# A change to a kernel

A Trainium2 kernel in raw Bass. Each change is traced through the code before it is run; then its result is given, and at the end why.

## The inputs

From the reference program:

~~~python
D_MODEL = 1024
BATCH = 1
SEQ = 512
DEPTH = 2
CTX_LEN = 256
GRID_W = 64
HEAD_DIM = 64
N_HEADS_A = (D_MODEL // 2) // HEAD_DIM
N_KV_A = N_HEADS_A // 4
GQA_GROUP = N_HEADS_A // N_KV_A
WINDOW = 128
BLOCK = 128
BAND = BLOCK + 2 * WINDOW
CONV_CH = D_MODEL // 4
CONV_W = 3
DIFF_DIM = 32
N_HEADS_C = (D_MODEL // 4) // (2 * DIFF_DIM)
N_EXPERTS = 16
EXPERT_FF = D_MODEL
CAPACITY_FACTOR = 2
ROPE_THETA = 10000.0
EPS = 1e-6
NEG_INF = -1e30
A_Q = N_HEADS_A * HEAD_DIM
A_KV = N_KV_A * HEAD_DIM
C_QK = N_HEADS_C * 2 * DIFF_DIM
C_V = N_HEADS_C * 2 * DIFF_DIM
PROJ_SPLITS = (A_Q, A_KV, A_KV, CONV_CH, CONV_CH, CONV_CH, C_QK, C_QK, C_V)
PROJ_DIM = A_Q + 2 * A_KV + 3 * CONV_CH + 2 * C_QK + C_V
MIX_DIM = A_Q + CONV_CH + C_V
kernel_name = 'hybrid_parallel_heads_ec_moe_dit'
_drawn_inputs = setup_inputs
def setup_inputs(seed: int = 0) -> dict:
    key = jax.random.key(seed)
    ks = jax.random.split(key, 20)
    D = D_MODEL
    f32 = jnp.float32
    def nrm(k, shape, s):
        return jax.random.normal(k, shape, f32) * s
    return {
        'x': nrm(ks[0], (BATCH, SEQ, D), 1.0),
        'c': nrm(ks[1], (BATCH, D), 1.0),
        'ctx': nrm(ks[2], (BATCH, CTX_LEN, D), 1.0),
        'c_ctx': nrm(ks[3], (D,), 1.0),
        'w_ada': nrm(ks[4], (DEPTH, D, 6 * D), 0.5 * D ** -0.5),
        'b_ada': nrm(ks[5], (DEPTH, 6 * D), 0.02),
        'norm1': 1.0 + nrm(ks[6], (DEPTH, D), 0.02),
        'norm2': 1.0 + nrm(ks[7], (DEPTH, D), 0.02),
        'w_in': nrm(ks[8], (DEPTH, D, PROJ_DIM), D ** -0.5),
        'w_out': nrm(ks[9], (DEPTH, MIX_DIM, D), MIX_DIM ** -0.5),
        'attn_sink': nrm(ks[10], (DEPTH, N_HEADS_A), 0.5),
        'conv_w': nrm(ks[11], (DEPTH, CONV_W, CONV_CH), CONV_W ** -0.5),
        'diff_lambda': nrm(ks[12], (DEPTH, 4, DIFF_DIM), 0.1),
        'diff_subln': 1.0 + nrm(ks[13], (DEPTH, 2 * DIFF_DIM), 0.02),
        'router': nrm(ks[14], (DEPTH, D, N_EXPERTS), D ** -0.5),
        'w_gate': nrm(ks[15], (DEPTH, N_EXPERTS, D, EXPERT_FF), D ** -0.5),
        'w_up': nrm(ks[16], (DEPTH, N_EXPERTS, D, EXPERT_FF), D ** -0.5),
        'w_down': nrm(ks[17], (DEPTH, N_EXPERTS, EXPERT_FF, D), EXPERT_FF ** -0.5),
        'norm_final': 1.0 + nrm(ks[18], (D,), 0.02),
    }
def setup_inputs(seed=0):
    import zlib
    import numpy as np
    out = dict(_drawn_inputs(seed))
    spreads = {}
    factors = {'norm1': 5.367,
     'norm2': 6.235,
     'attn_sink': 8.0,
     'diff_subln': 190.915,
     'norm_final': 23.819,
     'diff_lambda': 2.739}
    for name, (base, spread) in spreads.items():
        noise = np.random.default_rng([zlib.crc32(name.encode()), seed]).standard_normal(out[name].shape)
        drawn = base * np.exp(spread * noise) if base else spread * noise
        out[name] = __import__('jax').numpy.asarray(drawn.astype(out[name].dtype))
    for name, factor in factors.items():
        out[name] = (out[name] * factor).astype(out[name].dtype)
    return out
~~~

## The kernel

This version passes the check below. Parts that the changes do not touch are left out, as marked.

~~~python
import math
from contextlib import ExitStack
import numpy as np
import concourse.bass as bass
from concourse import mybir
F32 = mybir.dt.float32
F32R = mybir.dt.float32r
BF16 = mybir.dt.bfloat16
U32 = mybir.dt.uint32
ALU = mybir.AluOpType
ACT = mybir.ActivationFunctionType
AX_X = mybir.AxisListType.X
P = 128
GRID_W = 64
ROPE_THETA = 10000.0
EPS = 1e-6
MASKED = -1e30
RING = 12
SLOT = 2048
HEAD = 64
DIFF = 32
CAPACITY_FACTOR = 2
CONV_W = 3
def rope_tables(seq):
    pos = np.arange(seq)
    parts = []
# ... lines 27 to 38 left out
def build_program(nc, x, c, ctx, c_ctx, w_ada, b_ada, norm1, norm2, w_in, w_out, attn_sink, conv_w,
                  diff_lambda, diff_subln, router, w_gate, w_up, w_down, norm_final, rope, out):
    DEPTH, D, PROJ = w_in.shape
    SEQ, CTX = x.shape[1], ctx.shape[1]
    NX, NC = SEQ // P, CTX // P
    NB = NX + NC
    T = NB * P
    KD = D // P
    NE = router.shape[2]
    F = w_gate.shape[3]
    KF = F // P
    CAPX, CAPC = CAPACITY_FACTOR * SEQ // NE, CAPACITY_FACTOR * CTX // NE
    CAP = CAPX + CAPC
    HW = attn_sink.shape[1]
    NKV = HW // 4
    PAIRS = HW // 2
    HD = conv_w.shape[2] // (2 * DIFF)
    NG = 2 * HD
    assert (D, F, KD, NX, NC, NE, HW, HD, PROJ) == (1024, 1024, 8, 4, 2, 16, 8, 4, 2304)
    assert (CAPX, CAPC) == (64, 32)
    UNITS_E = 12
    es = ExitStack()
    def sb(name, shape, dt=F32):
        return es.enter_context(nc.sbuf_tensor(name, shape, dt))
    def sem(name):
        return es.enter_context(nc.semaphore(name))
    res = nc.dram_tensor("residual", (T, D), F32, kind="Internal").ap()
    xnd = nc.dram_tensor("normed_rows", (T, D), F32, kind="Internal").ap()
# ... lines 67 to 69 left out
    BIG = 7680
    def area(off, *dims):
        n = int(np.prod(dims))
        ap = arena[:, off:off + n]
        if len(dims) == 2:
            ap = ap.rearrange("p (a b) -> p a b", a=dims[0])
        return ap
    hT = area(0, 8, T)
    PT = [area(4 * T, 6, P), area(5 * T, 6, P)]
# ... lines 79 to 85 left out
    WK = BIG + 14592
# ... lines 87 to 92 left out
    PADX, PADC = SEQ + 2, CTX + 2
# ... lines 94 to 104 left out
    xsf = area(BIG + 11264, 8, CAP)
    sg = area(BIG + 12032, F)
    hrow = area(BIG + 13056, F)
    yg = area(BIG + 14080, D)
# ... lines 109 to 112 left out
    def part(name, off, *shape):
        return nc.alloc_sbuf_tensor_at(name, [P, *shape], F32R, offset=arena_at + 4 * off)
    DEPTH_SPLIT = 3
    whi = [part(f"whi{n}", SLOT * n, 2, D) for n in range(DEPTH_SPLIT)]
    wlo = [part(f"wlo{n}", SLOT * (DEPTH_SPLIT + n), 2, D) for n in range(DEPTH_SPLIT)]
    xhi = [part(f"xhi{n}", BIG + 5120 + 8 * CAP * n, 8, CAP) for n in range(2)]
    xlo = [part(f"xlo{n}", BIG + 5120 + 8 * CAP * (2 + n), 8, CAP) for n in range(2)]
# ... lines 120 to 133 left out
    mod = sb("mod", [P, DEPTH, 48, 2])
    acol = sb("acol", [P, DEPTH, 2, KD, 2])
# ... lines 136 to 151 left out
    gT = sb("gT", [CAP, NE])
    iT = sb("iT", [CAP, NE], U32)
    gcur = sb("gcur", [CAP, 1])
# ... lines 155 to 157 left out
    psum = es.enter_context(nc.psum_tensor("psum", [P, 4096], F32))
    def bank(b, n=512, off=0):
        return psum[:, b * 512 + off:b * 512 + off + n]
    units = []
    where = {}
    def plan(key, srcs):
        where[key] = len(units)
        units.extend(srcs)
    def ada_units(l, g):
        v = w_ada[l].rearrange("(h k p) n -> h p k n", p=P, k=4)
        return [(v[h, :, :, g * 512:(g + 1) * 512], 4) for h in range(2)]
    def win_units(l):
        v = w_in[l].rearrange("(k p) n -> p k n", p=P)
        order = [0, 1, 2, 6, 7, 8, 3, 5, 4]
        return [(v[:, :, 256 * j:256 * j + 256], 8) for j in order]
    def wout_units(l):
        v = w_out[l].rearrange("(h k p) n -> h p k n", p=P, k=2)
        return [(v[h], 2) for h in range(4)]
    ADA_REST = [(0, g) for g in range(4, 12)] + [(l, g) for l in range(1, DEPTH) for g in range(12)]
# ... lines 177 to 187 left out
    def slot(n, k):
        return ring[:, n % RING, :].rearrange("p (k m) -> p k m", k=k)
    def arrive(e, n):
        e.wait_ge(landed[n % RING], 16 * (n // RING + 1))
# ... lines 192 to 212 left out
    def dlink(e, ins):
        chains["d"] += 1
        ins.then_inc(dch, 1)
        e.wait_ge(dch, chains["d"])
    def alink(e, ins):
        chains["a"] += 1
        ins.then_inc(ach, 1)
        e.wait_ge(ach, chains["a"])
    def plink(e, ins):
        chains["p"] += 1
        ins.then_inc(pch, 1)
        e.wait_ge(pch, chains["p"])
    def nq(l):
        return NB if l < DEPTH - 1 else NX
# ... lines 227 to 251 left out
    ATT = [attention(l) for l in range(DEPTH)]
# ... lines 253 to 271 left out
    SIGNALS = [signals(l) for l in range(DEPTH)]
    stage_sem = {name: sem(name) for name in SIGNALS[0]}
    class Layer:
        def __init__(self, l):
            self.base = {name: sum(SIGNALS[j][name] for j in range(l)) for name in stage_sem}
        def __getitem__(self, name):
            return stage_sem[name]
        def __call__(self, name, value):
            return stage_sem[name], value + self.base[name]
    LS = [Layer(l) for l in range(DEPTH)]
# ... lines 282 to 284 left out
    ADA_AT = {1 + every * n: n for n in range(len(ADA_REST))}
    def mixc(k):
        return convo[:, k - 4, :] if k in (4, 5) else hT[:, k, :]
    def item_of(l, u):
        return ATT[l][1][u].item
    def toks(b):
        return slice(b * P, (b + 1) * P)
    def stream(b):
        return 0 if b < NX else 1
    def lam_init(l):
        return 0.8 - 0.6 * math.exp(-0.3 * l)
    def done_a(l, t):
        return LS[l]("pa", t + 1) if t < NB - 1 else (free, where[("win", l)] + 3)
    def done_b(l, t):
        return LS[l]("pb", t + 1) if t < NB - 1 else (free, where[("win", l)] + 6)
    def done_c(l, j):
        return LS[l]("pc", j // 2 + 1) if j % 2 == 0 else (free, where[("win", l)] + 7 + j // 2)
    def done_o(l, t):
        return LS[l]("po", t + 1) if t < nq(l) - 1 else (free, where[("wout", l)] + 4)
    GATE0, UP, GATE, DOWN, DOWN_LAST = 0, 4, 8, 12, 8
    PAIR_LOOPS = (NE - 2) // 2
    def unit_no(l, e, m):
        return e * UNITS_E + (where[("exp", l)] + m)
    def body_experts(eng):
        yield 0, 0
        with eng.Fori(0, PAIR_LOOPS) as i:
            yield i * 2 + 1, 1
            yield i * 2 + 2, 0
    def column(t, e):
        return t[:, e:e + 1] if isinstance(e, int) else t[:, bass.ds(e, 1)]
    ada_order = [(0, g) for g in range(4)] + ADA_REST
    block = es.enter_context(nc.Block())
    @block.sync
    def _(sp):
        def load(n):
            if n >= RING:
                sp.wait_ge(free, n - RING + 1)
            src, k = units[n]
            sp.dma_start(slot(n, k), src).then_inc(landed[n % RING], 16)
        n = 0
        for l in range(DEPTH):
            base = where[("exp", l)]
            while n < base:
                load(n)
                n += 1
            wv = [w[l].rearrange("e (h k p) f -> e h p k f", p=P, k=2) for w in (w_gate, w_up, w_down)]
            def load_matrix(which, expert, e, m0):
                for q in range(4):
                    m = base + m0 + q
                    sp.wait_ge(free, unit_no(l, e, m0 + q) + (1 - RING))
                    src = wv[which][expert, q] if isinstance(expert, int) else wv[which][bass.ds(expert, 1), q]
                    sp.dma_start(slot(m, 2), src).then_inc(landed[m % RING], 16)
            load_matrix(0, 0, 0, GATE0)
            for e, _ in body_experts(sp):
                load_matrix(1, e, e, UP)
                load_matrix(0, e + 1, e, GATE)
                load_matrix(2, e, e, DOWN)
            load_matrix(1, NE - 1, NE - 1, UP)
            load_matrix(2, NE - 1, NE - 1, DOWN_LAST)
            n = base + UNITS_E * NE
    @block.gpsimd
    def _(pool):
# ... lines 347 to 366 left out
        for l in range(DEPTH):
            L = LS[l]
            def rows(b):
                if l == 0:
                    return x[0, toks(b), :] if b < NX else ctx[0, (b - NX) * P:(b - NX + 1) * P, :]
                return res[toks(b), :]
# ... lines 373 to 401 left out
            def gather():
                pool.indirect_dma_start(out=xg[0:n_tok, :], out_offset=None, in_=xnd,
                                        in_offset=bass.IndirectOffsetOnAxis(ap=gidx[0:n_tok, 0:1], axis=0)
                                        ).then_inc(L["gat"], 16)
            gather()
            pool.wait_ge(*L("gat", 16))
            pool.wait_ge(*L("xt", 1))
            plink(pool, pool.tensor_copy(gidx[0:n_tok, :], iT[0:n_tok, 1:2]))
            gather()
            pool.sem_inc(L["yf"], 1)
            def idle(n):
                return pool.tensor_tensor(perch[:, n, :], perch[:, 3, :], perch[:, 3, :], ALU.add)
            def add_rows():
                pool.indirect_dma_start(out=res, out_offset=bass.IndirectOffsetOnAxis(ap=sidx[0:n_tok, 0:1], axis=0),
                                        in_=yg[0:n_tok, :], in_offset=None, compute_op=ALU.add
                                        ).then_inc(L["sc"], 16)
            with pool.Fori(0, NE - 2) as e:
                pool.wait_ge(*L("gat", e * 16 + 32))
                pool.wait_ge(*L("xt", e + 2))
                pool.tensor_copy(gidx[0:n_tok, :], iT[0:n_tok, bass.ds(e + 2, 1)]).then_inc(L["gi"], 1)
                pool.wait_ge(*L("gi", e * 2 + 1))
                idle(0)
                gather()
                pool.wait_ge(*L("yg", e + 1))
                pool.tensor_copy(sidx[0:n_tok, :], iT[0:n_tok, bass.ds(e, 1)]).then_inc(L["gi"], 1)
                pool.wait_ge(*L("gi", e * 2 + 2))
# ... lines 428 to 431 left out
            for e in (NE - 2, NE - 1):
                pool.wait_ge(*L("yg", e + 1))
                plink(pool, pool.tensor_copy(sidx[0:n_tok, :], iT[0:n_tok, e:e + 1]))
                add_rows()
                pool.wait_ge(*L("sc", e * 16 + 16))
                idle(2).then_inc(L["yf"], 1)
        pool.wait_ge(*LS[DEPTH - 1]("sc", 16 * NE))
        pool.dma_start(g1row[0], norm_final.rearrange("(a n) -> a n", a=1).broadcast_to([P, D])).then_inc(s_nf, 16)
        for t in range(3):
            pool.dma_start(o_x[t], res[toks(t), :]).then_inc(f_in[t % 3], 16)
# ... lines 442 to 449 left out
    def _(act):
# ... lines 451 to 470 left out
        for l in range(DEPTH):
            L = LS[l]
            for i in range(NB + 2):
                if i < NB:
# ... lines 475 to 481 left out
                    for k in range(4, 8):
                        ins = act.activation(hT[:, k, toks(t)], bank(1, P, (k - 4) * P), ACT.Identity,
                                             bias=mod[:, l, k, s:s + 1], scale=acol[:, l, 0, k, s:s + 1])
                    ins.then_inc(L["ha"], 1)
                if 1 <= i <= NB:
# ... lines 487 to 507 left out
            for i in range(NB + 1):
                if i < NB:
# ... lines 510 to 517 left out
                    act_last.then_inc(L["vdc"], 1)
                if i >= 1 and i - 1 < nq(l):
                    t = i - 1
                    act.wait_ge(*L("tb", t + 1))
# ... lines 522 to 531 left out
            for i in range(len(us) + 2):
                if i < len(us):
# ... lines 534 to 537 left out
                    act.activation(prob[i % 4][:, 0:u.width], bank(2 * (i % 2), u.width), ACT.Exp,
                                   bias=smx[:, 0, i % 8:i % 8 + 1], accum_out=smx[:, 1, i % 8:i % 8 + 1]
                                   ).then_inc(L["exp"], 1)
                if i >= 2 and us[i - 2].item.last == i - 2:
                    it = us[i - 2].item
                    act.wait_ge(*L("T", it.m + 1))
# ... lines 544 to 558 left out
            for i in range(nq(l) + 1):
# ... lines 560 to 568 left out
                if i >= 1:
                    t, s = i - 1, stream(i - 1)
                    act.wait_ge(*L("ot", t + 1))
                    if t >= 2:
                        act.wait_ge(*L("lg", t - 1))
                    for k in range(4, 8):
                        ins = act.activation(o_h[t % 2][:, k, :], bank(5, P, (k - 4) * P), ACT.Identity,
                                             bias=mod[:, l, 24 + k, s:s + 1], scale=acol[:, l, 1, k, s:s + 1])
                    ins.then_inc(L["oa"], 1)
                if i < nq(l):
                    t = i
                    act.wait_ge(*L("orc", t + 1))
                    act.activation(o_n[t % 2], o_x[t % 3], ACT.Copy, scale=stat[:, 2, t:t + 1]).then_inc(L["oxn"], 1)
            act.wait_ge(*L("asub", 1))
            act.activation(aff[:, 0:nq(l), :], aff[:, 0:nq(l), :], ACT.Exp).then_inc(L["aexp"], 1)
            def high(e, m0, *quarters):
                for q in quarters:
                    m = base + m0 + q
                    act.wait_ge(landed[m % RING], e * 16 + 16 * (m // RING + 1))
                    act.wait_ge(*L("used", e * UNITS_E + (m0 + q + 1)))
                    act.activation(whi[(m0 + q) % DEPTH_SPLIT][:], slot(m, 2), ACT.Copy).then_inc(L["hi"], 1)
            def silu(e, value):
                act.wait_ge(*L("used", value + DEPTH_SPLIT))
                act.activation(sg[0:CAP, :], psum[0:CAP, 1024:2048], ACT.Silu).then_inc(L["silu"], 1)
            def high_h(e):
                act.wait_ge(*L("th", e + 1))
                act.activation(hhi[:], psum[:, 0:1024].rearrange("p (f m) -> p f m", f=8)[:, :, 0:CAP], ACT.Copy
                               ).then_inc(L["hh"], 1)
            base = where[("exp", l)]
            high(0, GATE0, 0, 1, 2, 3)
            for e, _ in body_experts(act):
                high(e, UP, 0)
                silu(e, e * UNITS_E + UP if isinstance(e, int) and e == 0 else e * UNITS_E + (GATE + 4 - UNITS_E))
                high(e, UP, 1, 2, 3)
                high(e, GATE, 0, 1, 2, 3)
                high(e, DOWN, 0, 1, 2)
                high_h(e)
                high(e, DOWN, 3)
            e = NE - 1
            high(e, UP, 0)
            silu(e, e * UNITS_E + (GATE + 4 - UNITS_E))
            high(e, UP, 1, 2, 3)
            high(e, DOWN_LAST, 0, 1, 2)
            high_h(e)
            high(e, DOWN_LAST, 3)
        for t in range(NX):
            act.wait_ge(f_in[t % 3], 16 * (t // 3 + 1))
            alink(act, act.activation(o_n[t % 2], o_x[t % 3], ACT.Square, accum_out=stat[:, 0, t:t + 1]))
            act.activation(stat[:, 1, t:t + 1], stat[:, 0, t:t + 1], ACT.Sqrt, bias=eps[:], scale=1.0 / D
                           ).then_inc(f_rms, 1)
    @block.tensor
    def _(pe):
        mm, tr = pe.matmul, pe.transpose
        pe.wait_ge(s_const, 1)
        pe.wait_ge(s_cload, 16 * 10)
        tr(bank(0, 62), packr, ident[0:62, 0:62])
        tr(bank(1, 96), packb, ident[0:96, 0:96]).then_inc(s_pack, 1)
        pe.wait_ge(s_cs, 1)
        def ada_mm(gi):
            l, g = ada_order[gi]
            if gi:
                pe.wait_ge(s_col, gi)
            n = where[("ada", l, g)]
            for k in range(KD):
                if k % 4 == 0:
                    arrive(pe, n + k // 4)
                ins = mm(psum[0:2, 7 * 512:], cs[:, k, :], slot(n + k // 4, 4)[:, k % 4, :], start=k == 0,
                         stop=k == KD - 1)
                if k % 4 == 3:
                    ins.then_inc(free, 1)
        def ada_tr(gi):
            pe.wait_ge(s_row, gi + 1)
            for j in range(4):
                ins = tr(bank(7, 2, 2 * j), modrow[:, j * P:(j + 1) * P], ident[0:2, 0:2])
            ins.then_inc(s_adaT, 1)
# ... lines 644 to 646 left out
        for l in range(DEPTH):
            L = LS[l]
            last = l == DEPTH - 1
            win = where[("win", l)]
            for i in range(NB + 2):
# ... lines 652 to 660 left out
                if 1 <= i <= NB:
# ... lines 662 to 664 left out
                    if t >= 2:
                        pe.wait_ge(*L("kvc", t - 1))
                        pe.wait_ge(*L("rope", min(t - 1, NX)))
                    elif t == 0 and l == 0:
                        pe.wait_ge(s_col, 4)
                    for j in range(3):
                        if last and t >= NX and j < 2:
                            continue
                        if t == 0:
                            arrive(pe, win + j)
                        dst = bank(2 + t % 2, 256, 256 * j) if j < 2 else bank(4 + t % 2, 256)
                        for k in range(KD):
                            ins = mm(dst, hT[:, k, toks(t)], slot(win + j, 8)[:, k, :], start=k == 0, stop=k == KD - 1)
                        if t == (NX if last and j < 2 else NB) - 1:
                            ins.then_inc(free, 1)
                        elif j == 2:
# ... lines 681 to 694 left out
            for i in range(NB + 1):
                if i < NB:
# ... lines 697 to 702 left out
                    for j in range(3):
                        if last and t >= NX and j < 1:
                            continue
                        if t == 0:
                            arrive(pe, win + 3 + j)
                        dst = bank(2 + t % 2, 256, 256 * j) if j < 2 else bank(4 + t % 2, 256)
                        for k in range(KD):
                            ins = mm(dst, hT[:, k, toks(t)], slot(win + 3 + j, 8)[:, k, :], start=k == 0,
                                     stop=k == KD - 1)
                        if t == (NX if last and j < 1 else NB) - 1:
                            ins.then_inc(free, 1)
                        elif j == 2:
# ... lines 715 to 750 left out
            for i in range(len(us) + 3):
                if i < len(us):
# ... lines 753 to 780 left out
                    ins.then_inc(L["S"], 1)
                if 2 <= i < len(us) + 2 and us[i - 2].item.last == i - 2:
                    it = us[i - 2].item
                    pe.wait_ge(*L("scaled", it.last + 1))
# ... lines 785 to 790 left out
                    ins.then_inc(L["T"], 1)
                if i >= 3 and us[i - 3].item.last == i - 3:
                    it = us[i - 3].item
                    pe.wait_ge(*L("c4", it.m + 1))
                    if it.over:
                        pe.wait_ge(*L("c5", it.over))
                    if it.m % 2 == 0 and it.m:
                        pe.wait_ge(*L("mix", it.m // 2))
                    half = 64 * (it.h % 2)
# ... lines 800 to 804 left out
                    ins.then_inc(L["AV"], 1)
                if l == 0 and i in ADA_AT:
                    ada_mm(4 + ADA_AT[i])
                if l == 0 and i - 1 in ADA_AT:
                    ada_tr(4 + ADA_AT[i - 1])
            pe.wait_ge(*L("mix", len(items) // 2))
            pe.wait_ge(s_col, len(ada_order))
            for r in range(1 if last else 2):
                for k in range(KD):
                    ins = mm(bank(4 + 2 * r, P, k * P), mod[:, l, 16 + k, r:r + 1].broadcast_to([P, P]), ident[:],
                             start=True, stop=True)
                ins.then_inc(L["gx"], 1)
            pe.wait_ge(*L("dsq", 1))
            for cc in range(2):
                ins = mm(bank(2 * cc), halves[:], sqd[:, cc, 0:SEQ], start=True, stop=True)
                if not last:
                    ins = mm(bank(2 * cc + 1, CTX), halves[:], sqd[:, cc, SEQ:T], start=True, stop=True)
            ins.then_inc(L["dss"], 1)
            pe.wait_ge(*L("gxe", 1))
            for k in range(KD):
                ins = mm(psum[0:CAPX, 2048 + k * P:2048 + (k + 1) * P], mod[:, l, 40 + k, 0:1].broadcast_to([P, CAPX]),
                         ident[:], start=True, stop=True)
                if not last:
                    ins = mm(psum[CAPX:CAP, 2048 + k * P:2048 + (k + 1) * P],
                             mod[:, l, 40 + k, 1:2].broadcast_to([P, CAPC]), ident[:], start=True, stop=True)
            ins.then_inc(L["gx"], 1)
            wo = where[("wout", l)]
# ... lines 832 to 834 left out
            for i in range(nq(l) + 2):
                if i < nq(l):
# ... lines 837 to 839 left out
                    for k in range(KD):
                        if t == 0 and k % 2 == 0:
                            arrive(pe, wo + k // 2)
                        for n in range(2):
                            ins = mm(bank(2 * (t % 2) + n), mixc(k)[:, toks(t)], slot(wo + k // 2, 2)[:, k % 2, n * 512:(n + 1) * 512],
                                     start=k == 0, stop=k == KD - 1)
                        if t == nq(l) - 1 and k % 2 == 1:
                            ins.then_inc(free, 1)
                    if t < nq(l) - 1:
                        ins.then_inc(L["po"], 1)
                if 1 <= i <= nq(l):
                    t = i - 1
                    pe.wait_ge(*L("oxn", t + 1))
                    if t == 0:
                        pe.wait_ge(*L("gxe", 2 if last else 3))
                    else:
                        pe.wait_ge(*L("od", t))
                        pe.wait_ge(*L("oa", t))
                    for k in range(KD):
                        ins = tr(bank(4, P, k * P), o_n[t % 2][:, k * P:(k + 1) * P], ident[:])
                    ins.then_inc(L["ot"], 1)
                if i >= 2:
                    t = i - 2
                    pe.wait_ge(*L("od", t + 1))
                    pe.wait_ge(*L("oa", t + 1))
                    for k in range(KD):
                        ins = mm(bank(6, NE, t * NE), o_h[t % 2][:, k, :], rout[:, l, k, :], start=k == 0, stop=k == KD - 1)
                    ins.then_inc(L["lg"], 1)
            NR = NE if last else 48
            pe.wait_ge(*L("aff", 1))
            for b in range(NX):
                ins = tr(psum[0:NR, 3584 + b * P:3584 + (b + 1) * P], aff48[:, b, 0:NR], ident[:])
            ins.then_inc(L["aT"], 1)
            pe.wait_ge(*L("pad", 1))
            mm(psum[0:CAP, 3584:3584 + NE], vpad[0:NR, :], sel[0:NR, :], start=True, stop=True)
            mm(psum[0:CAP, 3584 + NE:3584 + 2 * NE], ipad[0:NR, :], sel[0:NR, :], start=True, stop=True
               ).then_inc(L["rows"], 1)
            pe.wait_ge(*L("ri", 1))
            pe.sem_inc(L["used"], DEPTH_SPLIT)
            def turn_rows(e):
                pe.wait_ge(*L("gat", e * 16 + 16))
                for k in range(KD):
                    ins = tr(bank(0, CAP, k * P), xg[0:CAP, k * P:(k + 1) * P], ident[0:CAP, 0:CAP])
                ins.then_inc(L["xt"], 1)
            def product(e, m0, b, hi, lo):
                for q in range(4):
                    pe.wait_ge(free, unit_no(l, e, m0 + q + 1))
                    wh, wl = whi[(m0 + q) % DEPTH_SPLIT], wlo[(m0 + q) % DEPTH_SPLIT]
                    for kk in range(2):
                        k = 2 * q + kk
                        for a, w in ((hi, wh), (hi, wl), (lo, wh)):
                            for n in range(2):
                                ins = mm(psum[0:CAP, (b + n) * 512:(b + n + 1) * 512], a[:, k, :],
                                         w[:, kk, n * 512:(n + 1) * 512], start=k == 0 and a is hi and w is wh,
                                         stop=k == KD - 1 and a is lo)
                    ins.then_inc(L["used"], 1)
            def turn_h(e):
                pe.wait_ge(*L("he", e + 1))
                for f in range(KF):
                    ins = tr(bank(0, CAP, f * P), hrow[0:CAP, f * P:(f + 1) * P], ident[0:CAP, 0:CAP])
                ins.then_inc(L["th"], 1)
                pe.wait_ge(*L("hs", e + 1))
            turn_rows(0)
            pe.wait_ge(*L("xs", 1))
            product(0, GATE0, 2, xhi[0], xlo[0])
            for e, par in body_experts(pe):
                turn_rows(e + 1)
                product(e, UP, 4, xhi[par], xlo[par])
                pe.wait_ge(*L("xs", e + 2))
                pe.wait_ge(*L("silu", e + 1))
                product(e, GATE, 2, xhi[1 - par], xlo[1 - par])
                turn_h(e)
                product(e, DOWN, 6, hhi, hlo)
            e = NE - 1
            product(e, UP, 4, xhi[1], xlo[1])
            turn_h(e)
            product(e, DOWN_LAST, 6, hhi, hlo)
    @block.vector
    def _(dve):
        tt, ts, stt = dve.tensor_tensor, dve.tensor_scalar, dve.scalar_tensor_tensor
        dlink(dve, dve.memset(halves[:], 0.0))
        for h in (0, 64):
            dve.memset(halves[h:h + 64, h:h + 64], 1.0 / HEAD)
        dve.wait_ge(s_pack, 1)
        dve.tensor_copy(bcol[:].rearrange("p l k -> p (l k)"), bank(1, 96))
        dlink(dve, dve.tensor_copy(pack[:], bank(0, 62)))
        for l in range(DEPTH):
            ts(sublc[:, l:l + 1], pack[:, 60 + l:61 + l], 1.0 - lam_init(l), None, ALU.mult)
        lv = lamr.rearrange("p (a two d) -> p a two d", two=2, d=DIFF)
        dlink(dve, tt(lamp[:].rearrange("p l j d -> p (l j) d"), lv[:, :, 0, :], lv[:, :, 1, :], ALU.mult))
        dve.sem_inc(s_packc, 1)
        dve.tensor_reduce(lam2[:].rearrange("p l j -> p (l j)"), lamp[:].rearrange("p l j d -> p (l j) d"),
                          axis=AX_X, op=ALU.add).then_inc(s_lamx, 1)
        dve.wait_ge(s_lam, 1)
        for l in range(DEPTH):
            stt(nlam[:, l:l + 1], lam2[:, l, 1:2], lam_init(l), lam2[:, l, 0:1], ALU.subtract, ALU.subtract)
        def ada_row(gi):
            l, g = ada_order[gi]
            if gi:
                dve.wait_ge(s_adaT, gi)
            dve.wait_ge(free, where[("ada", l, g)] + 2)
            dve.tensor_copy(modrow[:], psum[0:2, 7 * 512:]).then_inc(s_row, 1)
        def ada_col(gi):
            l, g = ada_order[gi]
            dve.wait_ge(s_adaT, gi + 1)
            tt(mod[:, l, 4 * g:4 * g + 4, :], bank(7, 8).rearrange("p (j s) -> p j s", s=2),
               bcol[:, l, 4 * g:4 * g + 4].unsqueeze(2).broadcast_to([P, 4, 2]), ALU.add).then_inc(s_col, 1)
            if g in (3, 9):
                which = 0 if g == 3 else 1
                dve.wait_ge(s_col, gi + 1)
                c0 = 8 if g == 3 else 32
                n0 = 16 + 16 * which + 8 * l
                stt(acol[:, l, which], mod[:, l, c0:c0 + 8, :], 1.0,
                    pack[:, n0:n0 + 8].unsqueeze(2).broadcast_to([P, 8, 2]), ALU.add, ALU.mult).then_inc(s_acol, 1)
        for gi in range(4):
            ada_row(gi)
            ada_col(gi)
        dve.wait_ge(s_acol, 1)
        def swap_sin(src, n, dim, tab, tmp):
            h = dim // 4
            S = tab[:, dim:2 * dim]
            s4 = src.rearrange("p (g ax half i) -> p g ax half i", ax=2, half=2, i=h)
            t4 = tmp.rearrange("p (g ax half i) -> p g ax half i", ax=2, half=2, i=h)
            S4 = S.rearrange("p (ax half i) -> p ax half i", ax=2, half=2)
            for w in range(2):
                tt(t4[:, :, :, w, :], s4[:, :, :, 1 - w, :],
                   S4[:, :, w, :].unsqueeze(1).broadcast_to([P, n, 2, h]), ALU.mult)
            return tab[:, 0:dim]
        for l in range(DEPTH):
            L = LS[l]
            last = l == DEPTH - 1
            dve.wait_ge(*L("tab", 16))
            for i in range(NB + 2):
                if i < NB:
# ... lines 974 to 976 left out
                    if t >= 2:
                        dve.wait_ge(*L("nt", t - 1))
                    ts(n_n[t % 2], n_x[t % 3], stat[:, 2, t:t + 1], None, ALU.mult).then_inc(L["xn"], 1)
                    dve.wait_ge(*L("nt", t + 1))
                    for k in range(4):
                        ins = ts(hT[:, k, toks(t)], bank(0, P, k * P), acol[:, l, 0, k, s:s + 1], mod[:, l, k, s:s + 1],
                                 ALU.mult, ALU.add)
                    ins.then_inc(L["hd"], 1)
                if 1 <= i <= NB and i - 1 < NX:
# ... lines 986 to 990 left out
                    C = swap_sin(bank(2 + t % 2), HW, HEAD, tab, rtmp)
                    q_out = rq[t % 2].rearrange("p (a s d) -> p s a d", s=2, d=HEAD)
                    dlink(dve, tt(q_out, bank(2 + t % 2).rearrange("p (s a d) -> p s a d", s=2, d=HEAD),
                                  C.unsqueeze(1).unsqueeze(1).broadcast_to([P, 2, 4, HEAD]), ALU.mult))
                    dlink(dve, tt(q_out, q_out, rtmp.rearrange("p (s a d) -> p s a d", s=2, d=HEAD), ALU.add))
                    dve.wait_ge(*L("kvc", t + 1))
                    swap_sin(kraw, NKV, HEAD, tab, rtmp[:, 0:P])
                    k_out = rk[t % 2].rearrange("p (a d) -> p a d", d=HEAD)
                    dlink(dve, tt(k_out, kraw.rearrange("p (a d) -> p a d", d=HEAD),
                                  C.unsqueeze(1).broadcast_to([P, NKV, HEAD]), ALU.mult))
                    tt(rk[t % 2], rk[t % 2], rtmp[:, 0:P], ALU.add).then_inc(L["rope"], 1)
                if i >= 2:
                    t = i - 2
# ... lines 1004 to 1007 left out
            for i in range(NB + 1):
                if i < NX:
# ... lines 1010 to 1016 left out
                    C = swap_sin(bank(2 + t % 2), 16, DIFF, ropet[:, t, 2 * HEAD:], rtmp)
                    dlink(dve, tt(rq[t % 2].rearrange("p (g d) -> p g d", d=DIFF),
                                  bank(2 + t % 2).rearrange("p (g d) -> p g d", d=DIFF),
                                  C.unsqueeze(1).broadcast_to([P, 16, DIFF]), ALU.mult))
                    tt(rq[t % 2], rq[t % 2], rtmp, ALU.add).then_inc(L["ropeb"], 1)
                if i >= 1:
                    t = i - 1
# ... lines 1024 to 1031 left out
            W = SEQ if last else PADX + PADC - 2
            for cc in range(2):
# ... lines 1034 to 1038 left out
                r = upad[:, cc, 1:1 + SEQ]
                tt(r, r, bank(2 + cc), ALU.mult).then_inc(L["cuc"], 1)
            dve.wait_ge(*L("cuc", 2))
            for cc in range(2):
                w = [pack[:, 48 + 6 * l + 2 * j + cc:49 + 6 * l + 2 * j + cc] for j in range(CONV_W)]
                dlink(dve, ts(ytmp[:, 0:W], upad[:, cc, 0:W], w[0], None, ALU.mult))
                dlink(dve, stt(ytmp[:, 0:W], upad[:, cc, 1:1 + W], w[1], ytmp[:, 0:W], ALU.mult, ALU.add))
                dlink(dve, stt(ytmp[:, 0:W], upad[:, cc, 2:2 + W], w[2], ytmp[:, 0:W], ALU.mult, ALU.add))
                dve.wait_ge(*done_c(l, 4 + cc))
                if not last:
                    tt(convo[:, cc, SEQ:T], ytmp[:, PADX:PADX + CTX], bank(4 + cc, CTX), ALU.mult)
                tt(convo[:, cc, 0:SEQ], ytmp[:, 0:SEQ], bank(2 + cc), ALU.mult).then_inc(L["cy"], 1)
                dve.wait_ge(*L("cy", cc + 1))
            items, us = ATT[l]
            for i in range(len(us) + 3):
# ... lines 1054 to 1057 left out
                if 1 <= i <= len(us):
# ... lines 1059 to 1063 left out
                    if u.j == 0:
                        ts(prob[j % 4][:, 0:w], prob[j % 4][:, 0:w], r, None, ALU.mult).then_inc(L["scaled"], 1)
                    else:
                        dlink(dve, tt(r, r, nlam[:, l:l + 1], ALU.mult))
                        p0 = prob[(j - 1) % 4][:, 0:w]
                        stt(p0, prob[j % 4][:, 0:w], r, p0, ALU.mult, ALU.add).then_inc(L["scaled"], 1)
                if 2 <= i < len(us) + 2 and us[i - 2].item.last == i - 2 and len(us[i - 2].item.blocks) > 4:
                    it = us[i - 2].item
                    dve.wait_ge(*L("T", it.m + 1))
# ... lines 1073 to 1075 left out
                    dve.tensor_copy(PT[it.m % 2][:, 4:4 + n, :], bank(5, n * P).rearrange("p (a m) -> p a m", a=n)
                                    ).then_inc(L["c5"], 1)
                if i >= 3 and us[i - 3].item.last == i - 3 and us[i - 3].item.m % 2:
                    it = us[i - 3].item
                    dve.wait_ge(*L("AV", it.m + 1))
                    dve.tensor_copy(mixc((6 if it.kind == "D" else 0) + it.h // 2)[:, toks(it.b)], bank(6, P)
                                    ).then_inc(L["mix"], 1)
                if l == 0 and i in ADA_AT:
                    ada_row(4 + ADA_AT[i])
                if l == 0 and i - 1 in ADA_AT:
                    ada_col(4 + ADA_AT[i - 1])
            for r in range(1 if last else 2):
# ... lines 1088 to 1091 left out
            dlink(dve, dve.reciprocal(srt[:, :, 0:tq], srt[:, :, 0:tq]))
            stt(hT[:, 6:8, 0:tq], hT[:, 6:8, 0:tq], sublc[:, l:l + 1], srt[:, :, 0:tq], ALU.mult, ALU.mult
                ).then_inc(L["dsub"], 1)
            n_tok = CAPX if last else CAP
            dve.wait_ge(*L("gx", 2 if last else 3))
            dve.tensor_copy(g2row[0:n_tok, :], psum[0:n_tok, 2048:3072]).then_inc(L["gxe"], 1)
            for i in range(nq(l) + 1):
                if i < nq(l):
                    t = i
                    dve.wait_ge(*done_o(l, t))
                    dve.wait_ge(*L(f"ox{t % 3}", 16 * (t // 3 + 1)))
                    dlink(dve, tt(o_t, bank(2 * (t % 2), D), g1row[stream(t)], ALU.mult))
                    tt(o_x[t % 3], o_x[t % 3], o_t, ALU.add).then_inc(L["x1"], 1)
                    dve.wait_ge(*L("ort", t + 1))
                    dve.reciprocal(stat[:, 2, t:t + 1], stat[:, 1, t:t + 1]).then_inc(L["orc"], 1)
                if i >= 1:
# ... lines 1108 to 1111 left out
                    for k in range(4):
                        ins = ts(o_h[t % 2][:, k, :], bank(4, P, k * P), acol[:, l, 1, k, s:s + 1],
                                 mod[:, l, 24 + k, s:s + 1], ALU.mult, ALU.add)
                    ins.then_inc(L["od"], 1)
            if last:
# ... lines 1117 to 1120 left out
            def per_block(col):
                return affm[:, col, 0:nb].unsqueeze(2).broadcast_to([P, nb, NE])
            dve.wait_ge(*L("lg", nb))
            dlink(dve, dve.tensor_reduce(affm[:, 0, 0:nb], lgt, axis=AX_X, op=ALU.max))
            tt(av, lgt, per_block(0), ALU.subtract).then_inc(L["asub"], 1)
            dve.wait_ge(*L("aexp", 1))
            dlink(dve, dve.tensor_reduce(affm[:, 0, 0:nb], av, axis=AX_X, op=ALU.add))
            dlink(dve, dve.reciprocal(affm[:, 1, 0:nb], affm[:, 0, 0:nb]))
            if not last:
                tt(aff48[:, 0:NC, 32:48], aff[:, NX:NB, :],
                   affm[:, 1, NX:NB].unsqueeze(2).broadcast_to([P, NC, NE]), ALU.mult)
            tt(aff48[:, :, 0:NE], aff[:, 0:NX, :], affm[:, 1, 0:NX].unsqueeze(2).broadcast_to([P, NX, NE]),
               ALU.mult).then_inc(L["aff"], 1)
            NR = NE if last else 48
            wk = work[0:NR, :]
            dve.wait_ge(*L("aT", 1))
            dlink(dve, dve.tensor_copy(wk, psum[0:NR, 3584:4096]))
            for r in range(CAPX // 8):
                v8, i8 = vals[0:NR, 8 * r:8 * r + 8], idx[0:NR, 8 * r:8 * r + 8]
                dlink(dve, dve.max(v8, wk))
                dlink(dve, dve.max_index(i8, v8, wk))
                dlink(dve, dve.match_replace(wk, v8, wk, -1.0))
            dve.tensor_copy(vpad[0:NE, 0:CAPX], vals[0:NE, :])
            if not last:
                dve.tensor_copy(vpad[32:48, CAPX:CAP], vals[32:48, 0:CAPC])
                ts(ipad[32:48, CAPX:CAP], idx[32:48, 0:CAPC], float(SEQ), None, ALU.add)
            dve.tensor_copy(ipad[0:NE, 0:CAPX], idx[0:NE, :]).then_inc(L["pad"], 1)
            dve.wait_ge(*L("rows", 1))
            dve.tensor_copy(gT[:, 0:NE], psum[0:CAP, 3584:3584 + NE])
            dve.tensor_copy(iT[:, 0:NE], psum[0:CAP, 3584 + NE:3584 + 2 * NE]).then_inc(L["ri"], 1)
            dve.wait_ge(*L("ri", 1))
            parts = [(0, 0, CAP)] if last else [(0, 0, CAPX), (1, CAPX, CAP)]
            turned = psum[:, 0:1024].rearrange("p (k m) -> p k m", k=8)
            base = where[("exp", l)]
            def low(e, m0, *quarters):
                for q in quarters:
                    b = (m0 + q) % DEPTH_SPLIT
                    dve.wait_ge(*L("hi", e * UNITS_E + (m0 + q + 1)))
                    tt(wlo[b][:], slot(base + m0 + q, 2), whi[b][:].bitcast(F32), ALU.subtract).then_inc(free, 1)
            def rows_in(e, par):
                dve.wait_ge(*L("xt", e + 1))
                for s, a, b in parts:
                    ins = tt(xsf[:, :, a:b], turned[:, :, a:b], acol[:, l, 1, :, s:s + 1].broadcast_to([P, 8, b - a]),
                             ALU.mult)
                ins.then_inc(L["xm"], 1)
                dve.wait_ge(*L("xm", e * 3 + 1))
                for s, a, b in parts:
                    ins = tt(xsf[:, :, a:b], xsf[:, :, a:b], mod[:, l, 24:32, s:s + 1].broadcast_to([P, 8, b - a]),
                             ALU.add)
                ins.then_inc(L["xm"], 1)
                dve.wait_ge(*L("xm", e * 3 + 2))
                dve.tensor_copy(xhi[par][:], xsf).then_inc(L["xm"], 1)
                dve.wait_ge(*L("xm", e * 3 + 3))
                tt(xlo[par][:], xsf, xhi[par][:].bitcast(F32), ALU.subtract).then_inc(L["xs"], 1)
            def gated(e, up_done):
                dve.wait_ge(*L("used", up_done + DEPTH_SPLIT))
                dve.wait_ge(*L("silu", e + 1))
                tt(hrow[0:CAP, :], psum[0:CAP, 2048:3072], sg[0:CAP, :], ALU.mult).then_inc(L["he"], 1)
            def low_h(e):
                dve.wait_ge(*L("hh", e + 1))
                tt(hlo[:], turned[:, :, 0:CAP], hhi[:].bitcast(F32), ALU.subtract).then_inc(L["hs"], 1)
            def rows_out(e, down_done):
                dve.tensor_copy(gcur[:], column(gT, e)).then_inc(L["gc"], 1)
                dve.wait_ge(*L("gc", e + 1))
                dve.wait_ge(*L("yf", e + 1))
                dve.wait_ge(*L("used", down_done + DEPTH_SPLIT))
                stt(yg[0:n_tok, :], psum[0:n_tok, 3072:4096], gcur[0:n_tok, :], g2row[0:n_tok, :], ALU.mult, ALU.mult
                    ).then_inc(L["yg"], 1)
            rows_in(0, 0)
            low(0, GATE0, 0, 1, 2, 3)
            for e, par in body_experts(dve):
                low(e, UP, 0, 1, 2)
                if not (isinstance(e, int) and e == 0):
                    rows_out(e - 1, e * UNITS_E + (DOWN + 4 - UNITS_E))
                rows_in(e + 1, 1 - par)
                low(e, UP, 3)
                low(e, GATE, 0, 1, 2)
                gated(e, e * UNITS_E + (UP + 4))
                low(e, GATE, 3)
                low(e, DOWN, 0, 1, 2)
                low_h(e)
                low(e, DOWN, 3)
            e = NE - 1
            low(e, UP, 0, 1, 2)
            rows_out(e - 1, e * UNITS_E + (DOWN + 4 - UNITS_E))
            low(e, UP, 3)
            low(e, DOWN_LAST, 0, 1, 2)
            gated(e, e * UNITS_E + (UP + 4))
            low_h(e)
            low(e, DOWN_LAST, 3)
            rows_out(e, e * UNITS_E + (DOWN_LAST + 4))
        dve.wait_ge(s_nf, 16)
        for t in range(NX):
            dve.wait_ge(f_rms, t + 1)
            dlink(dve, dve.reciprocal(stat[:, 2, t:t + 1], stat[:, 1, t:t + 1]))
            stt(o_x[t % 3], o_x[t % 3], stat[:, 2, t:t + 1], g1row[0], ALU.mult, ALU.mult).then_inc(f_out, 1)
    es.close()
_INS = ["x", "c", "ctx", "c_ctx", "w_ada", "b_ada", "norm1", "norm2", "w_in", "w_out", "attn_sink", "conv_w",
        "diff_lambda", "diff_subln", "router", "w_gate", "w_up", "w_down", "norm_final"]
def kernel(**inputs):
    import concourse.bacc as bacc
    from concourse.bass_utils import run_bass_kernel_spmd
    nc = bacc.Bacc("TRN2", target_bir_lowering=False, num_devices=1)
    arrays = {f"in_{n}": np.ascontiguousarray(inputs[n]) for n in _INS}
    shape = inputs["x"].shape
    arrays["rope_table"] = rope_tables(shape[1])
    args = [nc.dram_tensor(n, a.shape, mybir.dt.from_np(a.dtype), kind="ExternalInput").ap()
            for n, a in arrays.items()]
    args.append(nc.dram_tensor("out_y", shape, F32, kind="ExternalOutput").ap())
    build_program(nc, *args)
    r = run_bass_kernel_spmd(nc, [arrays], core_ids=[0])
    return r.results[0]["out_y"]
~~~

## The check

Each version is built for the chip and then run in the instruction-level simulator with its race detector on. The run must end, and the outputs must be finite and agree with the reference within bounds. A version can fail by a data race, a semaphore race, a deadlock, NaN or inf, wrong values, a read of memory that it has not written, or a refusal by the build. The simulator fills memory that was never written with NaN and refuses most reads of bytes that still belong to an earlier tile.

## Change 1, to the kernel above

~~~diff
--- before.py
+++ after.py
@@ -601,9 +601,9 @@
                 silu(e, e * UNITS_E + UP if isinstance(e, int) and e == 0 else e * UNITS_E + (GATE + 4 - UNITS_E))
                 high(e, UP, 1, 2, 3)
                 high(e, GATE, 0, 1, 2, 3)
-                high(e, DOWN, 0, 1, 2)
+                high(e, DOWN, 0)
                 high_h(e)
-                high(e, DOWN, 3)
+                high(e, DOWN, 1, 2, 3)
             e = NE - 1
             high(e, UP, 0)
             silu(e, e * UNITS_E + (GATE + 4 - UNITS_E))
@@ -881,8 +881,10 @@
                 for k in range(KD):
                     ins = tr(bank(0, CAP, k * P), xg[0:CAP, k * P:(k + 1) * P], ident[0:CAP, 0:CAP])
                 ins.then_inc(L["xt"], 1)
-            def product(e, m0, b, hi, lo):
+            def product(e, m0, b, hi, lo, between=None):
                 for q in range(4):
+                    if q == 2 and between:
+                        between(e)
                     pe.wait_ge(free, unit_no(l, e, m0 + q + 1))
                     wh, wl = whi[(m0 + q) % DEPTH_SPLIT], wlo[(m0 + q) % DEPTH_SPLIT]
                     for kk in range(2):
@@ -898,7 +900,6 @@
                 for f in range(KF):
                     ins = tr(bank(0, CAP, f * P), hrow[0:CAP, f * P:(f + 1) * P], ident[0:CAP, 0:CAP])
                 ins.then_inc(L["th"], 1)
-                pe.wait_ge(*L("hs", e + 1))
             turn_rows(0)
             pe.wait_ge(*L("xs", 1))
             product(0, GATE0, 2, xhi[0], xlo[0])
@@ -907,12 +908,13 @@
                 product(e, UP, 4, xhi[par], xlo[par])
                 pe.wait_ge(*L("xs", e + 2))
                 pe.wait_ge(*L("silu", e + 1))
-                product(e, GATE, 2, xhi[1 - par], xlo[1 - par])
-                turn_h(e)
+                product(e, GATE, 2, xhi[1 - par], xlo[1 - par], turn_h)
+                pe.wait_ge(*L("hs", e + 1))
                 product(e, DOWN, 6, hhi, hlo)
             e = NE - 1
             product(e, UP, 4, xhi[1], xlo[1])
             turn_h(e)
+            pe.wait_ge(*L("hs", e + 1))
             product(e, DOWN_LAST, 6, hhi, hlo)
     @block.vector
     def _(dve):
@@ -1157,21 +1159,25 @@
                     b = (m0 + q) % DEPTH_SPLIT
                     dve.wait_ge(*L("hi", e * UNITS_E + (m0 + q + 1)))
                     tt(wlo[b][:], slot(base + m0 + q, 2), whi[b][:].bitcast(F32), ALU.subtract).then_inc(free, 1)
-            def rows_in(e, par):
-                dve.wait_ge(*L("xt", e + 1))
-                for s, a, b in parts:
-                    ins = tt(xsf[:, :, a:b], turned[:, :, a:b], acol[:, l, 1, :, s:s + 1].broadcast_to([P, 8, b - a]),
-                             ALU.mult)
-                ins.then_inc(L["xm"], 1)
-                dve.wait_ge(*L("xm", e * 3 + 1))
-                for s, a, b in parts:
-                    ins = tt(xsf[:, :, a:b], xsf[:, :, a:b], mod[:, l, 24:32, s:s + 1].broadcast_to([P, 8, b - a]),
-                             ALU.add)
-                ins.then_inc(L["xm"], 1)
-                dve.wait_ge(*L("xm", e * 3 + 2))
-                dve.tensor_copy(xhi[par][:], xsf).then_inc(L["xm"], 1)
-                dve.wait_ge(*L("xm", e * 3 + 3))
-                tt(xlo[par][:], xsf, xhi[par][:].bitcast(F32), ALU.subtract).then_inc(L["xs"], 1)
+            def rows_in(e, par, *steps):
+                if 0 in steps:
+                    dve.wait_ge(*L("xt", e + 1))
+                    for s, a, b in parts:
+                        ins = tt(xsf[:, :, a:b], turned[:, :, a:b],
+                                 acol[:, l, 1, :, s:s + 1].broadcast_to([P, 8, b - a]), ALU.mult)
+                    ins.then_inc(L["xm"], 1)
+                if 1 in steps:
+                    dve.wait_ge(*L("xm", e * 3 + 1))
+                    for s, a, b in parts:
+                        ins = tt(xsf[:, :, a:b], xsf[:, :, a:b],
+                                 mod[:, l, 24:32, s:s + 1].broadcast_to([P, 8, b - a]), ALU.add)
+                    ins.then_inc(L["xm"], 1)
+                if 2 in steps:
+                    dve.wait_ge(*L("xm", e * 3 + 2))
+                    dve.tensor_copy(xhi[par][:], xsf).then_inc(L["xm"], 1)
+                if 3 in steps:
+                    dve.wait_ge(*L("xm", e * 3 + 3))
+                    tt(xlo[par][:], xsf, xhi[par][:].bitcast(F32), ALU.subtract).then_inc(L["xs"], 1)
             def gated(e, up_done):
                 dve.wait_ge(*L("used", up_done + DEPTH_SPLIT))
                 dve.wait_ge(*L("silu", e + 1))
@@ -1179,33 +1185,47 @@
             def low_h(e):
                 dve.wait_ge(*L("hh", e + 1))
                 tt(hlo[:], turned[:, :, 0:CAP], hhi[:].bitcast(F32), ALU.subtract).then_inc(L["hs"], 1)
+            def gate_column(e):
+                dve.tensor_copy(gcur[:], column(gT, e)).then_inc(L["gc"], 1)
             def rows_out(e, down_done):
-                dve.tensor_copy(gcur[:], column(gT, e)).then_inc(L["gc"], 1)
                 dve.wait_ge(*L("gc", e + 1))
                 dve.wait_ge(*L("yf", e + 1))
                 dve.wait_ge(*L("used", down_done + DEPTH_SPLIT))
                 stt(yg[0:n_tok, :], psum[0:n_tok, 3072:4096], gcur[0:n_tok, :], g2row[0:n_tok, :], ALU.mult, ALU.mult
                     ).then_inc(L["yg"], 1)
-            rows_in(0, 0)
+            rows_in(0, 0, 0, 1, 2, 3)
             low(0, GATE0, 0, 1, 2, 3)
             for e, par in body_experts(dve):
-                low(e, UP, 0, 1, 2)
-                if not (isinstance(e, int) and e == 0):
+                later = not (isinstance(e, int) and e == 0)
+                low(e, UP, 0)
+                if later:
+                    gate_column(e - 1)
+                low(e, UP, 1)
+                rows_in(e + 1, 1 - par, 0)
+                low(e, UP, 2)
+                if later:
                     rows_out(e - 1, e * UNITS_E + (DOWN + 4 - UNITS_E))
-                rows_in(e + 1, 1 - par)
+                rows_in(e + 1, 1 - par, 1)
                 low(e, UP, 3)
-                low(e, GATE, 0, 1, 2)
+                rows_in(e + 1, 1 - par, 2)
+                low(e, GATE, 0)
+                rows_in(e + 1, 1 - par, 3)
+                low(e, GATE, 1)
                 gated(e, e * UNITS_E + (UP + 4))
-                low(e, GATE, 3)
-                low(e, DOWN, 0, 1, 2)
+                low(e, GATE, 2, 3)
+                low(e, DOWN, 0)
                 low_h(e)
-                low(e, DOWN, 3)
+                low(e, DOWN, 1, 2, 3)
             e = NE - 1
-            low(e, UP, 0, 1, 2)
+            low(e, UP, 0, 1)
+            gate_column(e - 1)
+            low(e, UP, 2)
             rows_out(e - 1, e * UNITS_E + (DOWN + 4 - UNITS_E))
             low(e, UP, 3)
-            low(e, DOWN_LAST, 0, 1, 2)
+            gate_column(e)
+            low(e, DOWN_LAST, 0, 1)
             gated(e, e * UNITS_E + (UP + 4))
+            low(e, DOWN_LAST, 2)
             low_h(e)
             low(e, DOWN_LAST, 3)
             rows_out(e, e * UNITS_E + (DOWN_LAST + 4))
~~~

### Trace

1. The diff, in order.
   - ACT body: `high(e, DOWN, 0)`, then `high_h(e)`, then `high(e, DOWN, 1, 2, 3)` (hi, hh, whi, banks 0-1).
   - PE: `product` takes `between`, called at `q == 2`. `turn_h` loses its wait on hs. The body passes `turn_h` to the GATE product (banks 2-3) and waits hs before DOWN. The tail waits hs explicitly.
   - DVE: `rows_in` is split into steps 0 to 3 (xm, xs, xsf, xhi, xlo). `gate_column` is split from `rows_out` (gcur, gc).
   - DVE body and tail: `low`, `rows_in`, `rows_out`, `gated` and `low_h` are reordered.

2. Split-slot arithmetic. `pe.sem_inc(L["used"], DEPTH_SPLIT)` gives 3. `high` for unit u waits used >= u+1, so units 0..u-3 must be multiplied. `low(u)` waits hi >= u+1, and `product` for u waits for free through u. For e=0 the units are GATE0 0-3, UP 4-7, GATE 8-11, DOWN 12-15. For e=1, UP is 16-19.

3. Does the early `turn_h` deadlock at e=0? PE finishes units 4-7, waits xs >= 2 and silu >= 1, multiplies 8 and 9, then waits he >= 1.
   - DVE runs low 7, step 2, low 8, step 3 (xs=2), low 9, `gated`, low 10, low 11.
   - Low 9 needs high 9, which needs product 6. `gated` needs used >= 8+3, which is product 7. Neither needs anything beyond unit 7, so he arrives.
   - PE then transposes (th=1) and needs low 10 and 11. High 10 needs product 7 and high 11 needs product 8. This closes.

4. Does ACT block before `high_h`? High 12 needs used >= 13, which is product 9, exactly the last product before `turn_h`. The old order would have put high 14 (needing product 11) first. With only DOWN 0 ahead, th follows. High 13 needs product 10, available after low 10. DVE issues low 12 (hi 13), then `low_h` (hh=1). ACT issues high 12 before hh, so there is no cycle. Low 13 needs hi 14, after hh. PE waits hs >= 1 after product 11, then DOWN 12. No cycle.

5. Next body, e=1. Low 16 needs product 13. `gate_column(0)` has no wait. Low 17 needs product 14. Step 0 of rows 2 waits xt >= 3, from `turn_rows(2)`, which PE issues after product 15 and before UP.
   - Could its gather wait for the `rows_out(0)` that is now later in the DVE queue? `turn_rows(2)` waits gat >= 48. Gather 2 is in pool iteration 0, before `pool.wait_ge(*L("yg", e + 1))`, so it does not need yg=1. In general gather e+1 sits in pool iteration e-1 ahead of its wait for yg=e. The preceding iteration needs yg=e-1, from `rows_out(e-2)` in DVE body e-1. Part of the pool loop is left out, but it follows the yg wait of its own iteration.
   - Low 18 needs product 15, then `rows_out(0)` waits used >= 16+3. This closes.
   - Last body, e=14: step 0 of rows 15 waits xt 16. Gather 15 is in pool iteration 13, ahead of its wait for yg 14. This closes too.

6. Banks 0-1.
   - `turn_rows(e+1)` writes them, step 0 reads them, and `turn_h(e)` overwrites them. PE has waited xs >= e+2, from step 3, queued behind step 0 on DVE. The Trainium skill calls VectorE's queue strict FIFO, and the xm waits chain each step to the one before.
   - After `turn_h`, ACT reads for hhi and DVE reads after hh. PE writes 0-1 again only after `pe.wait_ge(*L("hs", e + 1))` before DOWN. The wait removed from `turn_h` is therefore replaced in both the body and the tail.
   - During `high_h` and `low_h`, PE works in banks 2-3. No two engines share a bank.

7. Do the transposes disturb the half-finished GATE sum? `start` happens only at k=0 into banks 2 and 3. The transposes write f*128 up to 896+96=992 columns, banks 0 and 1. The Trainium skill confines a clear to the bank containing the output, so the bits of banks 2-3 stay and q=2 accumulates.

8. Banks 4-5 and 2-3. `gated` reads 4-5 after UP. The next UP is behind PE's he wait. `gated` reads sg. `silu(e+1)` waits used >= 12(e+1)+3, which includes the GATE quarters issued after that he wait. GATE writes banks 2-3 only after silu(e+1), as before.

9. Banks 6-7. `rows_out(e-1)` reads them. DOWN of body e writes them after xs >= e+2. Steps 1 to 3 are all after `rows_out` in DVE order, so that read precedes xs. In the tail `rows_out(14)` precedes `gated`, whose he PE awaits. Ordered.

10. Operands. Does step 2 overwrite xhi[1-par] while it is read? Its old reader was UP of expert e-1 in body e-1, and `rows_out(e-1)`, queued earlier, waits for DOWN of that body. At e=0 in either layer, xhi[1] is written later than before the change. Step 3 waits xm at 3(e+1)+3. For e=0 the xm waits are 4, 5, 6 after rows 0 gave 3: correct. xsf is overwritten by step 0 only after the earlier step 3 on the same engine.
    hhi is rewritten in `high_h(e)` after th(e), which on PE comes behind DOWN of e-1. The Trainium skill says matmuls complete in program order. hlo follows hh. hrow is rewritten by `gated` after UP, behind the previous `turn_h`.
    The hhi and hlo declarations are left out, so their placement is not judged.

11. gcur. Bodies 1..14 make columns 0..13, the tail 14 and 15: 16 increments, as before. `rows_out(e)` waits gc >= e+1. In the tail gc=15 before `rows_out(14)` and 16 before `rows_out(15)`. Is `gate_column(15)` too early? `rows_out(14)` is ahead of it in the FIFO with low UP 3 between, so the old value has been consumed. In the body, the column for e-1 follows `rows_out(e-2)` with many operations between.

12. Tail, e=15, units 184-191 for UP and DOWN_LAST. DVE's low 188 and 189 need products 185 and 186. `gated` needs 187. ACT's high 190 needs 187, then `high_h` waits th. PE runs UP, `turn_h`, then waits hs. DVE's low 190 needs hi 191, which ACT issues before hh, then `low_h`. High 191 needs product 188, after hs. DVE has low 191 last. This closes.

13. Builder aspects. The wait values are the same kinds of loop expression, and `later` is a Python condition on an int e. No buffer, dtype or operand shape changes. The order of free and hi increments stays by unit, so SP's ring waits keep their meaning.

14. Forecast: no fault found. The riskiest new access is `turn_h` writing banks 0-1 in the middle of GATE. It is closed by `pe.wait_ge(*L("xs", e + 2))` before it and the hs wait before DOWN, with high 12 needing only product 9. The remaining doubt is the hidden placement of hhi and hlo. A pass is expected.

Verdict before the run: it passes the check (chance of passing: 91 in 100).

### Result

The version failed with a data race.

~~~text
RaceCondition: Single-core race (core 0)
WRITE(gcur) without proper synchronization with prior op READ(gcur) which is DVE instruction #1008, but this WRITE is only synchronized with DVE instructions through #1006.
Prior Instruction I-10124 : DVE TensorScalarPtr wait:S[used]>=187 out=[dt.float32@arena_set+21760:[[25348, 96], [1, 1024]]] in=[dt.float32@psum_set+3072:[[4096, 96], [1, 1024]], dt.float32@gcur_set:[[1, 96], [1, 1]], dt.float32@arena_set+24320:[[25348, 96], [1, 1024]]] op0=AluOpType.mult reverse0=False op1=AluOpType.mult reverse1=False apply_transpose=False is_tensor_scalar_addr=False is_scalar_tensor_tensor=True is_tensor_tensor_scan=False negate_second_output=False  update:S[yg]++1
Current Instruction I-10127 : DVE TensorCopy out=[dt.float32@gcur_set:[[1, 96], [1, 1]]] in=[dt.float32@gT_set+15:[[16, 96], [1, 1]]]  update:S[gc]++1
~~~

## Trying a fix

The message sets the gcur write of `gate_column(15)` (gT offset 15) against DVE #1008, the `stt` of `rows_out(14)` (`used` >= 184+3), covered only through #1006. In the tail, `gate_column(14)` is #1006, `low` of UP 2 is #1007 and `low` of UP 3 is #1009. The wait gc >= 15 covers #1006. The wait of `low` UP 3 on `hi` leads back through older products only. The added tail line `gate_column(e)` thus relies on queue order, which is no completion. A repair can make that write wait for the read. The `stt` raises yg to 15, so waiting for 15 there is direct and keeps the early copy; moving it below `gated` would also do. Body columns follow `rows_in` steps whose xm waits cover the previous read.

~~~diff
--- before.py
+++ after.py
@@ -1223,4 +1223,5 @@
             rows_out(e - 1, e * UNITS_E + (DOWN + 4 - UNITS_E))
             low(e, UP, 3)
+            dve.wait_ge(*L("yg", e))
             gate_column(e)
             low(e, DOWN_LAST, 0, 1)
~~~

In the tail e is 15, and yg reaches 15 only when `rows_out(14)` completes, so the gcur write is ordered after its read. That `stt` is already queued ahead and needs nothing from later DVE work, so no cycle forms. The sixteenth yg increment follows the wait on DVE. Layer 0's bodies ran before the message; layer 1 repeats the order with its base counts. The rest of the tail remains the main risk. Chance of passing: 93 in 100.

The patched version passed the check.

The run confirms that waiting for yg 15 orders the tail's copy behind the read and that no further fault shows in either layer; the patched version was not run on a chip. The patch cures the fault and keeps the hoisted copy. It gives up only the freedom to start that copy, and what follows it on DVE, before the `stt` completes. Placing `gate_column(e)` right after `gated` should also serve, by its used wait, but was not run.

## Why change 1 failed

The rule comes from the message: queue order alone does not order a write behind an earlier read on the same engine.

Before the change, the tail's copy stood inside the last `rows_out`, behind `gated`. `gated` waits used >= 191, so the product of the last UP unit is done. That product needed the free increment of `low(e, UP, 3)`, which is queued behind the `stt`.

A chip is probably unharmed. The Trainium skill's VectorE page gives stale reads for a read after a write, removed by one intervening operation. Here the order at stake is a write after a read, the queue is strict FIFO and a full operation intervenes. Not run.

The trace in hindsight. Step 11 went wrong. It asked whether `gate_column(15)` was too early and closed with "`rows_out(14)` is ahead of it in the FIFO with low UP 3 between, so the old value has been consumed". That takes queue position as proof of completion, although this code chains dependent Vector operations with `dlink` or explicit waits.

The step's body case, "many operations between", has the right result for a weak reason. Besides the xm wait of step 2 of `rows_in`, `gated` gives the order again: its used wait requires `low(e, UP, 3)`, also queued behind `rows_out(e - 1)`. The next `gate_column` follows both.

Step 10 closed the xsf reuse on "the same engine" alone. The real cover is PE's xs wait before the `turn_rows` that raises xt. The deadlock and tail counts in steps 3 to 5 and 12 recount correctly, and step 14's "no fault found" fell with step 11.

To carry over. When a write into a single buffer is moved towards its previous reader on the same engine, name the wait or explicit drain that proves that reader finished. Operations in between count for this checker only if one of them is an explicit drain, or if one of their waits depends on the completion of the reader or of an engine instruction queued after it.
